# A change to a kernel

A Trainium2 kernel in Tile. Each change is traced through the code before it is run; then its result is given, and at the end why.

## The inputs

From the reference program:

~~~python
D_MODEL = 1024
BATCH = 1
SEQ = 4096
DEPTH = 1
D_MIX = D_MODEL
SWA_WIDTH = D_MIX // 2
SWA_HEAD_DIM = 64
SWA_Q_HEADS = SWA_WIDTH // SWA_HEAD_DIM
SWA_KV_HEADS = 2
SWA_GROUP = SWA_Q_HEADS // SWA_KV_HEADS
WINDOW = 128
BLOCK = 128
ROPE_THETA = 500000.0
ROT_DIM = SWA_HEAD_DIM // 4
GLA_WIDTH = D_MIX - SWA_WIDTH
GLA_HEADS = 4
GLA_DK = GLA_WIDTH // 2 // GLA_HEADS
GLA_DV = GLA_WIDTH // GLA_HEADS
GLA_RANK = 16
GLA_TAU = 16.0
GLA_CHUNK = 64
IN_SPLITS = (
    SWA_Q_HEADS * SWA_HEAD_DIM,
    SWA_KV_HEADS * SWA_HEAD_DIM,
    SWA_KV_HEADS * SWA_HEAD_DIM,
    SWA_WIDTH,
    GLA_HEADS * GLA_DK,
    GLA_HEADS * GLA_DK,
    GLA_HEADS * GLA_DV,
    GLA_WIDTH,
    GLA_RANK,
)
D_IN_PROJ = sum(IN_SPLITS)
EPS = 1e-5
ALPHA = (2 * DEPTH) ** 0.25
BETA = (8 * DEPTH) ** -0.25
kernel_name = 'hymba_swa_sink_gla_deepnorm'
_first_inputs = setup_inputs
_narrow_inputs = setup_inputs
~~~

The reference program's inputs, by name, type and shape:

~~~text
x: float32 [1, 4096, 1024]
positions: int32 [1, 4096]
w_in: float32 [1, 1024, 2832]
gla_w_gate_up: float32 [1, 16, 256]
gla_b_gate: float32 [1, 256]
attn_sinks: float32 [1, 8]
gla_norm_w: float32 [1, 128]
w_out: float32 [1, 1024, 1024]
ln_g: float32 [1, 1024]
ln_b: float32 [1, 1024]
~~~

## The kernel

This version passes the check below.

~~~python
import math
from contextlib import ExitStack
import numpy as np
import concourse.bass as bass
from concourse import mybir
from concourse._compat import with_exitstack
F32 = mybir.dt.float32
F32R = mybir.dt.float32r
I32 = mybir.dt.int32
U32 = mybir.dt.uint32
AF = mybir.ActivationFunctionType
ALU = mybir.AluOpType
AX = mybir.AxisListType
PSUM = bass.MemoryType.PSUM
DRAM = bass.MemoryType.DRAM
P = 128
D = 1024
NK = D // P
HALF = 8
THETA = 500000.0
EPS = 1e-5
ALPHA = 2.0 ** 0.25
NEG = -3.0e38
TWO_PI = 2.0 * math.pi
C1 = 6.28125
C2 = 8.0 * 2.4187564849853515625e-4
C3 = TWO_PI - C1 - C2
MAGIC = 12582912.0
INV_FREQ = [
    float(v)
    for v in (THETA ** (-np.arange(HALF, dtype=np.float64) / HALF)).astype(np.float32)
]
WA = 512 + 256 + 512
WB = 272 + 256 + 512 + 512
K_ID = 0
K_CUM = 128
K_IND = 256
K_CAUS = 258
K_END = 386
@with_exitstack
def layer_kernel(
    ctx: ExitStack,
    tc,
    xt: bass.AP,
    xn: bass.AP,
    pos: bass.AP,
    w_a: bass.AP,
    w_b: bass.AP,
    w_o: bass.AP,
    w_up: bass.AP,
    b_up: bass.AP,
    sinks: bass.AP,
    norm_w: bass.AP,
    ln_g: bass.AP,
    ln_b: bass.AP,
    cst: bass.AP,
    out: bass.AP,
):
    nc = tc.nc
    NB = xt.shape[0]
    act, dve, pool, pe, sp = nc.scalar, nc.vector, nc.gpsimd, nc.tensor, nc.sync
    cp = ctx.enter_context(tc.tile_pool(name="cp", bufs=1))
    wp = ctx.enter_context(tc.tile_pool(name="wp", bufs=1))
    xp = ctx.enter_context(tc.tile_pool(name="xp", bufs=1))
    xw = ctx.enter_context(tc.tile_pool(name="xw", bufs=2))
    ps = ctx.enter_context(tc.tile_pool(name="ps", bufs=2, space=PSUM))
    dr = ctx.enter_context(tc.tile_pool(name="dr", bufs=1, space=DRAM))
    def after(ins, earlier):
        tc.add_manual_dep(
            ins,
            earlier.name,
            mybir.DependencyInfo(mybir.DependencyClass.NoSync, mybir.DependencyReason.DATA),
            reason="table",
        )
    def bank(tag, name):
        return ps.tile([P, 512], F32, tag=tag, name=name)
    mixd = [
        [dr.tile([P, 4, P], F32, tag=f"mx{n}_{h}", name=f"mx{n}_{h}") for h in range(2)]
        for n in range(NB)
    ]
    sumd = [dr.tile([2, 256], F32, tag=f"sm{n}", name=f"sd{n}") for n in range(NB)]
    def split(hdst, ldst, src, heng, leng):
        if heng is act:
            act.copy(hdst, src)
        elif heng is pool:
            pool.tensor_scalar(hdst, src, 1.0, 1.0, ALU.mult, ALU.mult)
        else:
            heng.tensor_copy(hdst, src)
        leng.tensor_tensor(ldst, src, hdst, ALU.subtract)
    def load_chunk(ws, src, k, c0, n, slot, width):
        raw = ws.tile([P, n], F32, tag=f"wraw{n}", name=f"wraw{slot}_{k}")
        sp.dma_start(raw, src[k, :, c0 : c0 + n])
        h = wp.tile([P, width], F32R, tag=f"wh{slot}_{k}", name=f"wh{slot}_{k}")[:, :n]
        l = wp.tile([P, width], F32R, tag=f"wl{slot}_{k}", name=f"wl{slot}_{k}")[:, :n]
        return h, l, raw
    def load_group(wr, src, c0, n, slot, width, early=False):
        hs, ls = [], []
        for k in range(NK):
            raw = wr.tile([P, 512], F32, tag="wraw", name=f"wraw{slot}_{k}")
            sp.dma_start(raw[:, :n], src[k, :, c0 : c0 + n])
            h = wp.tile([P, width], F32R, tag=f"wh{slot}_{k}", name=f"wh{slot}_{k}")
            l = wp.tile([P, width], F32R, tag=f"wl{slot}_{k}", name=f"wl{slot}_{k}")
            split(h[:, :n], l[:, :n], raw[:, :n], act, dve if early or k % 2 == 0 else pool)
            hs.append(h)
            ls.append(l)
        return hs, ls
    def load_halves(wr, src, c0, slot):
        hs, ls = ([wp.tile([P, 512], F32R, tag=f"w{t}{slot}_{k}", name=f"w{t}{slot}_{k}") for k in range(NK)] for t in "hl")
        for i in range(2):
            c = slice(256 * i, 256 * i + 256)
            for k in range(0, NK, 2):
                raw = wr.tile([P, 512], F32, tag="wraw", name=f"wraw{slot}_{k}_{i}")
                for j in range(2):
                    r = raw[:, 256 * j : 256 * j + 256]
                    sp.dma_start(r, src[k + j, :, c0 + 256 * i : c0 + 256 * i + 256])
                    split(hs[k + j][:, c], ls[k + j][:, c], r, act, dve)
        return hs, ls
    xq = xp.tile([P, 4, 2, NK, P], F32R, tag="xq", name="xq")
    def rows_of(n, places=4):
        return xq[:, n % places, 0], xq[:, n % places, 1]
    def fetch_x(n):
        raws = []
        for q in range(2):
            raws.append(xw.tile([P, 4, P], F32, tag="xraw", name=f"xraw{n}_{q}"))
            sp.dma_start(raws[q], xt[n][:, 4 * q : 4 * q + 4])
        return raws
    def split_x(n, raws, heng, leng, places=4):
        h, l = rows_of(n, places)
        for q in range(2):
            s = slice(4 * q, 4 * q + 4)
            split(h[:, s], l[:, s], raws[q], heng, leng)
            yield h, l
    def load_x(n, heng, leng, places):
        for x in split_x(n, fetch_x(n), heng, leng, places):
            pass
        return x
    def project(dst, x, wg, n, k0=0, k1=NK):
        hs, ls = wg
        for k in range(k0, k1):
            a, b = x[0][:, k, :], x[1][:, k, :]
            pe.matmul(dst[:, :n], a, hs[k][:, :n], start=(k == 0), stop=False)
            pe.matmul(dst[:, :n], a, ls[k][:, :n], start=False, stop=False)
            pe.matmul(dst[:, :n], b, hs[k][:, :n], start=False, stop=(k == NK - 1))
    def project_turned(dst, x, wg, cols, k0=0, k1=NK):
        hs, ls = wg
        for k in range(k0, k1):
            a, b = (x[:, :, i, k, :] for i in range(2))
            for i, c in enumerate(cols):
                o = dst[:, 256 * i : 256 * i + 256]
                c = slice(c * P, (c + 1) * P)
                pe.matmul(o, hs[k][:, c], a, start=(k == 0 and i == 0), stop=False)
                pe.matmul(o, hs[k][:, c], b, start=False, stop=False)
                pe.matmul(o, ls[k][:, c], a, start=False, stop=(k == NK - 1 and i == 1))
    with ExitStack() as pa:
        e1 = pa.enter_context(tc.tile_pool(name="e1", bufs=1))
        wr = pa.enter_context(tc.tile_pool(name="wra", bufs=3))
        with ExitStack() as pstart:
            ws = pstart.enter_context(tc.tile_pool(name="wrs", bufs=8))
            wz = pstart.enter_context(tc.tile_pool(name="wz", bufs=1))
            zero = wz.tile([P, 512], F32, tag="zero", name="zero")
            warm = wz.tile([P, 512], F32R, tag="warm", name="warm")
            dve.memset(zero, 0.0)
            dve.tensor_copy(warm, zero)
            pw = bank("c", "warm")
            for i in range(11):
                pe.matmul(pw, warm[:, :P], warm, start=(i == 0), stop=(i == 10))
            raws, xs = [], []
            for m in range(2):
                xs.append(rows_of(m))
            w = []
            for c in range(4):
                s = slice(2 * c, 2 * c + 2)
                for m in range(2):
                    raws.append(ws.tile([P, 2, P], F32, tag="xr2", name=f"xraw{m}_{c}"))
                    sp.dma_start(raws[-1], xt[m][:, s])
                    w.append(load_chunk(ws, w_a, 2 * c + m, 0, 512, 0, 512))
            w += [load_chunk(ws, w_a, k, 512, 256, 1, 272) for k in range(NK)]
            posi = wz.tile([P, NB], I32, tag="posi", name="posi")
            sp.dma_start(posi, pos)
            for c in range(4):
                s = slice(2 * c, 2 * c + 2)
                for m in range(2):
                    split(xs[m][0][:, s], xs[m][1][:, s], raws[2 * c + m], act, dve)
                    split(*w[2 * c + m], act, dve)
            for h, l, raw in w[8:16]:
                split(h, l, raw, act, dve)
            posf = wz.tile([P, NB], F32, tag="posf", name="posf")
            dve.tensor_copy(posf, posi)
            freq = wz.tile([P, HALF], F32, tag="freq", name="freq")
            for i, f in enumerate(INV_FREQ):
                pool.memset(freq[:, i : i + 1], f)
            cosT = e1.tile([P, NB, 2, HALF], F32, tag="cosT", name="cosT")
            sinT = e1.tile([P, NB, 2, HALF], F32, tag="sinT", name="sinT")
            ang = wz.tile([P, NB, HALF], F32, tag="ang", name="ang")
            t1 = wz.tile([P, NB, HALF], F32, tag="t1", name="t1")
            dve.tensor_tensor(
                ang,
                posf.unsqueeze(2).to_broadcast([P, NB, HALF]),
                freq.unsqueeze(1).to_broadcast([P, NB, HALF]),
                ALU.mult,
            )
            dve.tensor_scalar(t1, ang, 1.0 / TWO_PI, MAGIC, ALU.mult, ALU.add)
            dve.tensor_scalar(t1, t1, MAGIC, None, ALU.subtract)
            for c in (C1, C2, C3):
                dve.scalar_tensor_tensor(ang, t1, -c, ang, ALU.mult, ALU.add)
            dve.tensor_scalar(ang, ang, math.pi, -math.pi, ALU.min, ALU.max)
            dve.scalar_tensor_tensor(t1, ang, -1.0, ang, ALU.mult, ALU.max)
            dve.tensor_scalar(t1, t1, -1.0, math.pi / 2, ALU.mult, ALU.add)
            for r in range(2):
                act.activation(sinT[:, :, r, :], ang, AF.Sin)
                act.activation(cosT[:, :, r, :], t1, AF.Sin)
            wq, wkv = (([h for h, _, _ in w[i : i + 8]], [l for _, l, _ in w[i : i + 8]]) for i in (0, 8))
        e2 = pa.enter_context(tc.tile_pool(name="e2", bufs=2))
        a1 = pa.enter_context(tc.tile_pool(name="a1", bufs=1))
        a2 = pa.enter_context(tc.tile_pool(name="a2", bufs=2))
        a4 = pa.enter_context(tc.tile_pool(name="a4", bufs=4))
        cs = cp.tile([P, K_END], F32, tag="cs", name="cs")
        sp.dma_start(cs, cst[:, :K_END])
        ident = cs[:, K_ID : K_ID + P]
        cum = cp.tile([P, P], F32R, tag="cum", name="cum")
        act.copy(cum, cs[:, K_CUM : K_CUM + P])
        caus = cs[:, K_CAUS : K_CAUS + P].bitcast(U32)
        snk = a1.tile([P, 8], F32, tag="snk", name="snk")
        nsnk = a1.tile([P, 8], F32, tag="nsnk", name="nsnk")
        sp.dma_start(snk, sinks.partition_broadcast(P))
        dve.tensor_scalar(nsnk, snk, -1.0, None, ALU.mult)
        upt = e1.tile([P, P], F32, tag="upt", name="upt")
        dve.tensor_tensor(upt, cs[:, K_CAUS : K_CAUS + P], ident, ALU.subtract)
        upper = upt.bitcast(U32)
        neg = e1.tile([P, 1], F32, tag="neg", name="neg")
        pool.memset(neg, NEG)
        wur = cp.tile([P, 256], F32, tag="wur", name="wur")
        pool.memset(wur, 0.0)
        for i in range(4):
            sp.dma_start(wur[32 * i : 32 * i + 16, :], w_up)
            if i % 2 == 0:
                sp.dma_start(wur[32 * i + 16 : 32 * i + 17, :], b_up)
        wuh = cp.tile([P, 256], F32R, tag="wuh", name="wuh")
        act.copy(wuh, wur)
        dve.tensor_tensor(wuh[64:, :], wur[64:, :], wuh[64:, :], ALU.subtract)
        nrm = cp.tile([P, P], F32, tag="nrm", name="nrm")
        sp.dma_start(nrm, norm_w.partition_broadcast(P))
        r4 = [cp.tile([P, 4, 32], F32R, tag=f"r4{i}", name=f"r4{i}") for i in range(2)]
        for i in range(2):
            pool.memset(r4[i].bitcast(F32), 0.0)
            pool.memset(r4[i][:, 0:4:2, 16:17].bitcast(F32), 1.0)
        kd = e1.tile([P, 2, 2, 4, P], F32R, tag="kd", name="kd")
        pool.memset(kd[:, :, :, 3, :].bitcast(F32), 0.0)
        v0 = a4.tile([P, 2, P], F32R, tag="vv", name="vz")
        pool.memset(v0.bitcast(F32), 0.0)
        vvs = {-1: v0}
        tanh = [None]
        def swapped(n):
            return n % 4 < (n - 1) % 4
        def a_q(n, pq):
            qk = e2.tile([P, 10, 64], F32, tag="qk", name=f"qk{n}")
            act.copy(qk[:, :8, :].rearrange("p h d -> p (h d)"), pq)
            return qk
        def a_kv(n, pkv, qk):
            act.copy(qk[:, 8:, :].rearrange("p h d -> p (h d)"), pkv[:, :P])
            cosb = cosT[:, n].rearrange("p a b -> p (a b)").unsqueeze(1).to_broadcast([P, 10, 16])
            sinb = sinT[:, n].rearrange("p a b -> p (a b)").unsqueeze(1).to_broadcast([P, 10, 16])
            ra = e1.tile([P, 10, 16], F32, tag="ra", name=f"ra{n}")
            rb = e1.tile([P, 10, 16], F32, tag="rb", name=f"rb{n}")
            dve.tensor_tensor(ra, qk[:, :, 0:16], cosb, ALU.mult)
            dve.tensor_tensor(rb, qk[:, :, 0:16], sinb, ALU.mult)
            dve.tensor_tensor(qk[:, :, 0:8], ra[:, :, 0:8], rb[:, :, 8:16], ALU.subtract)
            dve.tensor_tensor(qk[:, :, 8:16], ra[:, :, 8:16], rb[:, :, 0:8], ALU.add)
            kk = e2.tile([P, 2, 2, 64], F32, tag="kk", name=f"kk{n}")
            dve.tensor_copy(kk, qk[:, 8:, :].unsqueeze(2).to_broadcast([P, 2, 2, 64]))
            vv = a4.tile([P, 2, P], F32R, tag="vv", name=f"vv{n}")
            vs = vv.rearrange("p a (b d) -> p (a b) d", b=2)
            vin = pkv[:, P : 2 * P].rearrange("p (a d) -> p a d", a=2)
            act.copy(vs[:, 0:4:3, :], vin)
            dve.tensor_tensor(vs[:, 1:3, :], vin, vs[:, 0:4:3, :], ALU.subtract)
            vvs[n] = vv
            return kk
        def a_turn_k(n, kk):
            cur = n % 4
            tk = bank("tp", f"tk{n}")
            for kv in range(2):
                pe.transpose(tk[:, kv * P : (kv + 1) * P], kk[:, kv].rearrange("p a d -> p (a d)"), ident)
            tkv = tk[:, : 2 * P].rearrange("p (a s) -> p a s", a=2)
            act.copy(kd[:, :, 0, cur, :], tkv)
            dve.tensor_tensor(kd[:, :, 1, cur, :], tkv, kd[:, :, 0, cur, :], ALU.subtract)
        def a_turn_q(n, qk):
            tq = bank("tp", f"tq{n}")
            for j in range(4):
                pe.transpose(
                    tq[:, j * P : (j + 1) * P],
                    qk[:, 2 * j : 2 * j + 2, :].rearrange("p h d -> p (h d)"),
                    ident,
                )
            qs = e1.tile([P, 8, P], F32R, tag="qs", name=f"qs{n}")
            tqv = tq.rearrange("p (j s) -> p j s", j=4)
            act.copy(qs[:64, :4, :], tqv[:64])
            dve.tensor_tensor(qs[64:, :4, :], tqv[:64], qs[:64, :4, :], ALU.subtract)
            act.copy(qs[:64, 4:, :], tqv[64:])
            dve.tensor_tensor(qs[64:, 4:, :], tqv[64:], qs[:64, 4:, :], ALU.subtract)
            return qs
        sgs = {}
        def a_gate(n, pg):
            if n % 2 == 0:
                sgs[n] = sgs[n + 1] = a2.tile([P, 4, 2, P], F32, tag="sg", name=f"sg{n}")
            sg = sgs[n][:, 2 * (n % 2) : 2 * (n % 2) + 2].rearrange("p j m s -> p (j m s)")
            tanh[0] = act.activation(sg, pg, AF.Tanh, scale=0.5)
            dve.scalar_tensor_tensor(sg, sg, 1.0, pg, ALU.add, ALU.mult)
        def a_scores(n, qs):
            cur, prv = n % 4, (n - 1) % 4
            lo, hi = min(cur, prv), max(cur, prv)
            ci = 0 if swapped(n) else 1
            mx = a2.tile([P, 8], F32, tag="mx", name=f"mx{n}")
            ngm = a2.tile([P, 8], F32, tag="ngm", name=f"ngm{n}")
            den = a2.tile([P, 8], F32, tag="den", name=f"den{n}")
            es = a2.tile([P, 8], F32, tag="es", name=f"es{n}")
            rec = a2.tile([P, 8], F32, tag="rec", name=f"rec{n}")
            upb = upper.unsqueeze(1).to_broadcast([P, 2, P])
            pn = []
            for g in range(2):
                gs = slice(4 * g, 4 * g + 4)
                sc = []
                for h2 in range(2):
                    psc = bank("cd"[g], f"psc{n}_{g}_{h2}")
                    for e in range(2):
                        h = 4 * g + 2 * h2 + e
                        o = psc[:, e * 256 : (e + 1) * 256]
                        for hl in range(2):
                            pe.matmul(
                                o,
                                qs[:, h, :],
                                kd[:, g, hl, lo : hi + 1 : hi - lo, :],
                                start=(hl == 0),
                                stop=(hl == 1),
                            )
                    v = psc.rearrange("p (e b s) -> p e b s", e=2, b=2)
                    dve.copy_predicated(v[:, :, ci, :], upb, neg.unsqueeze(2).to_broadcast([P, 2, P]) if n == 0 else v[:, :, 1 - ci, :])
                    h = 4 * g + 2 * h2
                    dve.tensor_reduce(mx[:, h : h + 2], v[:, :, ci, :], axis=AX.X, op=ALU.max)
                    sc += [v[:, e, ci, :] for e in range(2)]
                    if h2 == 0:
                        yield
                dve.scalar_tensor_tensor(ngm[:, gs], mx[:, gs], -0.125, nsnk[:, gs], ALU.mult, ALU.min)
                dve.tensor_tensor(es[:, gs], ngm[:, gs], snk[:, gs], ALU.add)
                pr = a2.tile([P, 4, P], F32, tag="pr", name=f"pr{n}_{g}")
                for i in range(4):
                    h = 4 * g + i
                    act.activation(
                        pr[:, i], sc[i], AF.Exp, bias=ngm[:, h : h + 1], scale=0.125, accum_out=den[:, h : h + 1]
                    )
                act.activation(es[:, gs], es[:, gs], AF.Exp)
                dve.tensor_tensor(den[:, gs], den[:, gs], es[:, gs], ALU.add)
                dve.reciprocal(rec[:, gs], den[:, gs])
                dve.tensor_tensor(pr, pr, rec[:, gs].unsqueeze(2).to_broadcast([P, 4, P]), ALU.mult)
                pn.append(pr)
                yield pn
        def a_out(n, pn):
            att = a1.tile([P, 512], F32, tag="att", name=f"att{n}")
            tmp = a1.tile([P, 512], F32, tag="tmp", name=f"tmp{n}")
            pos_ = [bank("d", f"po{n}_{g}") for g in range(2)]
            parts = {}
            def turn(g):
                pt = bank("tp", f"pt{n}_{g}")
                for i in range(4):
                    pe.transpose(pt[:, i * P : (i + 1) * P], pn[g][:, i], ident)
                hl = a2.tile([P, 2, 4, P], F32, tag="hl", name=f"hl{n}_{g}")
                ptv = pt.rearrange("p (h s) -> p h s", h=4)
                hr = hl[:, 0].bitcast(F32R)
                act.copy(hr, ptv)
                dve.tensor_tensor(hl[:, 1].bitcast(F32R), ptv, hr, ALU.subtract)
                for i in range(2):
                    for b in range(2):
                        sg_ = 1 - 2 * b
                        o = a1.tile([P, 4, P], F32R, tag=f"p{b}{i}", name=f"p{b}{i}_{n}_{g}")
                        pool.affine_select(
                            o,
                            hl[:, i],
                            [[0, 4], [sg_, P]],
                            ALU.is_gt if b else ALU.is_ge,
                            0.0,
                            base=0,
                            channel_multiplier=-sg_,
                        )
                        parts[g, b, i] = o
            def mul(g):
                po = pos_[g]
                for i in range(2):
                    for b in range(2):
                        pe.matmul(
                            po,
                            vvs[n - b][:, g, :],
                            parts.pop((g, b, i)).rearrange("p h s -> p (h s)"),
                            start=(b == 0 and i == 0),
                            stop=(b == 1 and i == 1),
                        )
                m, c = (slice(0, 64), slice(64, 128)) if g == 0 else (slice(64, 128), slice(0, 64))
                act.copy(tmp[m], po[c])
                dve.tensor_tensor(att[m], po[m], tmp[m], ALU.add)
            turn(0)
            yield
            turn(1)
            yield
            mul(0)
            yield
            mul(1)
            yield
            dve.scalar_tensor_tensor(
                att.rearrange("p (j s) -> p j s", j=4),
                att.rearrange("p (j s) -> p j s", j=4),
                0.5,
                sgs[n][:, :, n % 2, :],
                ALU.mult,
                ALU.mult,
            )
            sp.dma_start(mixd[n][0].rearrange("p a s -> p (a s)"), att)
            yield
        scores, wb, qks, kks = None, {}, {}, {}
        for n in range(NB):
            last = n == NB - 1
            raws = fetch_x(n + 2) if 0 < n < NB - 2 else None
            both = n in (0, NB - 2)
            group = [n, n + 1] if both else [] if n in (1, NB - 1) else [n]
            pqs = [bank("pj", f"pq{m}") for m in group]
            for i in range(4):
                for m, pq in zip(group, pqs):
                    project(pq, xs[m], wq, 512, 2 * i, 2 * i + 2)
                if scores:
                    pn = next(scores)
            for m, pq in zip(group, pqs):
                qks[m] = a_q(m, pq)
            if n == NB - 2:
                wb["v"] = load_group(wr, w_b, 528, 512, 0, 512)
            for m in group:
                pkv = bank("tp" if n == 0 else "pj", f"pkv{m}")
                project(pkv, xs[m], wkv, 256)
                kks[m] = a_kv(m, pkv, qks[m])
            if n == 0:
                wg = load_halves(wr, w_a, 768, 2)
                raws = fetch_x(2)
            if n == NB - 2:
                wb["q"] = load_group(wr, w_b, 0, 272, 1, 272)
            if n == 2:
                wb["k"] = load_group(wr, w_b, 272, 256, 3, 256)
            po = a_out(n - 1, pn) if n > 0 else iter(())
            pg = bank("pj", f"pg{n}")
            next(po, None)
            parts = split_x(n + 2, raws, pool, dve) if raws else iter(())
            cols = (0, 1) if n % 2 == 0 else (2, 3)
            xpair = xq[:, n // 2 % 2 * 2 : n // 2 % 2 * 2 + 2]
            project_turned(pg, xpair, wg, cols, 0, 3)
            next(po, None)
            project_turned(pg, xpair, wg, cols, 3, 6)
            next(po, None)
            next(parts, None)
            a_turn_k(n, kks[n])
            project_turned(pg, xpair, wg, cols, 6, 7)
            qs = a_turn_q(n, qks[n])
            xs.extend(parts)
            project_turned(pg, xpair, wg, cols, 7, 8)
            next(po, None)
            if last:
                bx_next = load_x(0, pool, dve, 2)
                wb["g"] = load_group(wr, w_b, 1040, 512, 2, 512)
            a_gate(n, pg)
            next(po, None)
            scores = a_scores(n, qs)
        for pn in scores:
            pass
        for _ in a_out(NB - 1, pn):
            pass
    table = act.preload_act_table_set("natural_log_exp_and_others")
    after(table.ins, tanh[0].ins)
    def log_(dst, src, **kw):
        after(act.activation(dst, src, AF.Ln, **kw).ins, table.ins)
    with ExitStack() as pb:
        wr = pb.enter_context(tc.tile_pool(name="wrb", bufs=3))
        f1 = pb.enter_context(tc.tile_pool(name="f1", bufs=1))
        f2 = pb.enter_context(tc.tile_pool(name="f2", bufs=2))
        b1 = pb.enter_context(tc.tile_pool(name="b1", bufs=1))
        b2 = pb.enter_context(tc.tile_pool(name="b2", bufs=2))
        am = [b1.tile([P, 4, P], F32, tag=f"am{i}", name=f"am{i}") for i in range(2)]
        diag = [
            [xq[:, 2 + i, t // 2, 4 * (t % 2) : 4 * (t % 2) + 4].rearrange("p (j a) s -> p j a s", j=2) for i in range(2)]
            for t in range(4)
        ]
        qbh, qbl, sbh, sbl = diag
        for i in range(2):
            for t in (qbh, qbl, sbh, sbl):
                pool.memset(t[i].bitcast(F32), 0.0)
            pool.memset(am[i], 0.0)
        causb = caus.unsqueeze(1).to_broadcast([P, 4, P])
        B = [dict() for _ in range(NB)]
        def b_qr(n, pq):
            rin = pq[:, 256:272].unsqueeze(1).to_broadcast([P, 2, 16])
            act.copy(r4[n % 2][:, 0:4:2, :16], rin)
            dve.tensor_tensor(r4[n % 2][:, 1:4:2, :16], rin, r4[n % 2][:, 0:4:2, :16], ALU.subtract)
            q = f1.tile([P, 256], F32, tag="q", name=f"bqs{n}")
            act.mul(q, pq[:, :256], 0.125)
            B[n]["q"] = q
        def b_turn_r(n):
            tr = bank("tp", f"tr{n}")
            pe.transpose(tr[:, :P], r4[n % 2].rearrange("p a b -> p (a b)").bitcast(F32), ident)
            rT = f2.tile([P, P], F32R, tag="rT", name=f"rT{n}")
            act.copy(rT, tr[:, :P])
            B[n]["rT"] = rT
        def b_decay(n):
            pz = bank("d", f"pz{n}")
            pe.matmul(pz[:, :256], B[n]["rT"], wuh, start=True, stop=True)
            la = f1.tile([P, 256], F32, tag="la", name=f"la{n}")
            lt = f1.tile([P, 256], F32, tag="lt", name=f"lt{n}")
            act.activation(lt, pz[:, :256], AF.Abs)
            act.activation(lt, lt, AF.Exp, scale=-1.0)
            log_(lt, lt, bias=1.0)
            dve.scalar_tensor_tensor(la, pz[:, :256], 0.0, lt, ALU.min, ALU.subtract)
            B[n]["raw"] = la
            lah = f2.tile([P, 256], F32R, tag="lah", name=f"lah{n}")
            lal = f2.tile([P, 256], F32R, tag="lal", name=f"lal{n}")
            split(lah, lal, la, act, dve)
            B[n]["la"] = lah, lal
        def b_sums(n):
            lah, lal = B[n]["la"]
            pc = bank("d", f"pc{n}")
            pe.matmul(pc[:, :256], cum[:, :P], lah, start=True, stop=False)
            pe.matmul(pc[:, :256], cum[:, :P], lal, start=False, stop=True)
            r0 = f1.tile([P, 256], F32, tag="r0", name=f"r0{n}")
            r1 = f1.tile([P, 256], F32, tag="r1", name=f"r1{n}")
            dve.tensor_tensor(r0[0:32], B[n]["raw"][0:32], pc[0:32, :256], ALU.subtract)
            act.copy(r1[96:], pc[96:, :256])
            sp.dma_start(sumd[n][0:1, :], r0[0:1, :])
            sp.dma_start(sumd[n][1:2, :], r1[127:128, :])
            sm = b2.tile([P, 2, 2], F32, tag="sm", name=f"sm{n}")
            with nc.allow_non_contiguous_dma(reason="one row to one column"):
                sp.dma_start(sm, sumd[n].rearrange("r (j p) -> p r j", p=P))
            B[n]["sm"] = sm
            ee = f1.tile([P, 256], F32, tag="ee", name=f"ee{n}")
            ff = f1.tile([P, 256], F32, tag="ff", name=f"ff{n}")
            act.activation(ff, pc[:, :256], AF.Exp, scale=-1.0 / 16.0)
            act.activation(ee, pc[:, :256], AF.Exp, scale=1.0 / 16.0)
            B[n]["ff"] = ff
            qp = f1.tile([P, 256], F32, tag="qp", name=f"qp{n}")
            pool.tensor_tensor(qp, B[n]["q"], ee, ALU.mult)
            B[n]["qp"] = qp
        def b_state(n):
            if n == 0:
                return
            st, e = B[n - 1]["tot"], n % 2
            dd = b2.tile([P, 2], F32, tag="dd", name=f"dd{n}")
            dve.tensor_tensor(dd, B[n]["sm"][:, 0, :], B[n - 1]["sm"][:, 1, :], ALU.add)
            act.activation(dd, dd, AF.Exp, scale=1.0 / 16.0)
            B[n]["dd"] = dd
            s_new = b2.tile([P, 2, P], F32, tag="st", name=f"st{n}")
            for j in range(2):
                dve.tensor_scalar(s_new[:, j, :], st[:, j, :], B[n]["dd"][:, j : j + 1], None, ALU.mult)
            B[n]["st"] = s_new
            for a in range(2):
                rows = slice(64 * a, 64 * a + 64)
                act.copy(sbh[e][rows, :, a, :], s_new[rows])
                pool.tensor_tensor(
                    sbl[e][rows, :, a, :], s_new[rows], sbh[e][rows, :, a, :], ALU.subtract
                )
        def b_k(n, pk):
            kp = f1.tile([P, 256], F32, tag="kp", name=f"kp{n}")
            dve.tensor_tensor(kp, pk[:, :256], B[n]["ff"], ALU.mult)
            B[n]["kp"] = kp
        def b_turn(n):
            kp, qp, e = B[n]["kp"], B[n]["qp"], n % 2
            tp = bank("tp", f"tb{n}")
            for j in range(2):
                pe.transpose(tp[:, j * P : (j + 1) * P], qp[:, j * P : (j + 1) * P], ident)
            for j in range(2):
                pe.transpose(tp[:, (2 + j) * P : (3 + j) * P], kp[:, j * P : (j + 1) * P], ident)
            th = b2.tile([P, 4, P], F32R, tag="th", name=f"bth{n}")
            tl = b2.tile([P, 4, P], F32R, tag="tl", name=f"btl{n}")
            split(th, tl, tp.rearrange("p (a s) -> p a s", a=4), act, dve)
            for a in range(2):
                rows = slice(64 * a, 64 * a + 64)
                act.copy(qbh[e][rows, :, a, :], th[rows, :2, :])
                dve.tensor_copy(qbl[e][rows, :, a, :], tl[rows, :2, :])
            kph = b2.tile([P, 256], F32R, tag="kph", name=f"kph{n}")
            kpl = b2.tile([P, 256], F32R, tag="kpl", name=f"kpl{n}")
            split(kph, kpl, kp, act, pool)
            B[n]["t"], B[n]["kh"] = (th, tl), (kph, kpl)
        def b_attn(n):
            e = n % 2
            th, tl = B[n]["t"]
            pat = bank("c", f"pat{n}")
            for j in range(2):
                o = pat[:, j * 256 : (j + 1) * 256]
                qh_ = qbh[e][:, j].rearrange("p a s -> p (a s)")
                ql_ = qbl[e][:, j].rearrange("p a s -> p (a s)")
                pe.matmul(o, th[:, 2 + j, :], qh_, start=True, stop=False)
                pe.matmul(o, th[:, 2 + j, :], ql_, start=False, stop=False)
                pe.matmul(o, tl[:, 2 + j, :], qh_, start=False, stop=True)
            dve.copy_predicated(am[e], causb, pat.rearrange("p (h s) -> p h s", h=4))
            ah = b1.tile([P, 4, P], F32R, tag="ah", name=f"ah{n}")
            al = b1.tile([P, 4, P], F32R, tag="al", name=f"al{n}")
            split(ah, al, am[e], act, dve)
            B[n]["a"] = ah, al
        def b_update(n):
            kph, kpl = B[n]["kh"]
            vv = B[n]["v"]
            pu = bank("d", f"pu{n}")
            for j in range(2):
                o = pu[:, j * 256 : (j + 1) * 256]
                js = slice(j * P, (j + 1) * P)
                vh, vl = (vv[:, 2 * j : 2 * j + 2, i, :] for i in range(2))
                pe.matmul(o, kph[:, js], vh, start=True, stop=False)
                pe.matmul(o, kph[:, js], vl, start=False, stop=False)
                pe.matmul(o, kpl[:, js], vh, start=False, stop=True)
            tot = b2.tile([P, 2, P], F32, tag="tot", name=f"tot{n}")
            puv = pu.rearrange("p (j a v) -> p j a v", j=2, a=2)
            for a in range(2):
                rows = slice(64 * a, 64 * a + 64)
                if n > 0:
                    dve.tensor_tensor(tot[rows], puv[rows, :, a, :], B[n]["st"][rows], ALU.add)
                else:
                    dve.tensor_copy(tot[rows], puv[rows, :, a, :])
            B[n]["tot"] = tot
        def b_split_v(n, pv):
            vv = f2.tile([P, 4, 2, P], F32R, tag="vv", name=f"bvv{n}")
            split(vv[:, :, 0, :], vv[:, :, 1, :], pv.rearrange("p (h v) -> p h v", h=4), act, dve)
            B[n]["v"] = vv
        def b_gate(n, pg):
            gs = b1.tile([P, 512], F32, tag="gs", name=f"gs{n}")
            gw = b2.tile([P, 4, P], F32, tag="gw", name=f"gw{n}")
            act.activation(gs, pg, AF.Abs)
            act.activation(gs, gs, AF.Exp, scale=-1.0)
            log_(gs, gs, bias=1.0)
            dve.scalar_tensor_tensor(gs, pg, 0.0, gs, ALU.min, ALU.subtract)
            act.activation(gs, gs, AF.Exp)
            dve.tensor_tensor(
                gw,
                pg.rearrange("p (h v) -> p h v", h=4),
                nrm.unsqueeze(1).to_broadcast([P, 4, P]),
                ALU.mult,
            )
            pool.tensor_tensor(gw, gw, gs.rearrange("p (h v) -> p h v", h=4), ALU.mult)
            B[n]["gw"] = gw
        def b_out(n):
            e = n % 2
            (th, tl), (ah, al), vv = B[n]["t"], B[n]["a"], B[n]["v"]
            om = b1.tile([P, 4, P], F32, tag="om", name=f"om{n}")
            for j in range(2):
                po = bank("c", f"bo{n}_{j}").rearrange("p (a i v) -> p a i v", a=2, i=2)
                for a in range(2):
                    h = 2 * j + a
                    pe.matmul(po[:, a], ah[:, h, :], vv[:, h], start=(a == 0), stop=False)
                for a in range(2):
                    h = 2 * j + a
                    pe.matmul(
                        po[:, a, 0], al[:, h, :], vv[:, h, 0], start=False, stop=(n == 0 and a == 1)
                    )
                if n > 0:
                    o = po[:, :, 0, :]
                    sh_ = sbh[e][:, j].rearrange("p a v -> p (a v)")
                    sl_ = sbl[e][:, j].rearrange("p a v -> p (a v)")
                    pe.matmul(o, th[:, j, :], sh_, start=False, stop=False)
                    pe.matmul(o, th[:, j, :], sl_, start=False, stop=False)
                    pe.matmul(o, tl[:, j, :], sh_, start=False, stop=True)
                oj = om[:, 2 * j : 2 * j + 2, :]
                act.copy(oj, po[:, :, 1, :])
                dve.tensor_tensor(oj, po[:, :, 0, :], oj, ALU.add)
            sq = b1.tile([P, 4, P], F32, tag="gs", name=f"sq{n}")
            ms = b2.tile([P, 4], F32, tag="ms", name=f"ms{n}")
            rs = b2.tile([P, 4], F32, tag="rs", name=f"rs{n}")
            nt = b2.tile([P, 4], F32, tag="nt", name=f"nt{n}")
            act.activation(sq, om, AF.Square)
            dve.tensor_reduce(ms, sq, axis=AX.X, op=ALU.add)
            rsqrt_eps(act, dve, log_, ms, rs, nt, 1.0 / P)
            og = b1.tile([P, 512], F32, tag="og", name=f"og{n}")
            for h in range(4):
                hs = slice(h * P, (h + 1) * P)
                dve.scalar_tensor_tensor(
                    og[:, hs], om[:, h, :], rs[:, h : h + 1], B[n]["gw"][:, h, :], ALU.mult, ALU.mult
                )
            B[n]["og"] = og
        def b_store(n):
            og = B[n]["og"]
            to = bank("tp", f"to{n}")
            for h in range(4):
                hs = slice(h * P, (h + 1) * P)
                pe.transpose(to[:, hs], og[:, hs], ident)
            mb = b1.tile([P, 512], F32, tag="mb", name=f"mb{n}")
            act.copy(mb, to)
            sp.dma_start(mixd[n][1].rearrange("p a s -> p (a s)"), mb)
            B[n].clear() if n + 1 >= NB else None
        wo = [None, None]
        for n in range(NB):
            x, last = bx_next, n == NB - 1
            if not last:
                bx_next = load_x(n + 1, pool, dve, 2)
            pq = bank("pj", f"bq{n}")
            project(pq, x, wb["q"], 272, 0, 4)
            if n > 0:
                b_attn(n - 1)
                b_state(n - 1)
            project(pq, x, wb["q"], 272, 4, NK)
            b_qr(n, pq)
            pv = bank("pj", f"bv{n}")
            project(pv, x, wb["v"], 512, 0, 1)
            if n > 0:
                b_update(n - 1)
            project(pv, x, wb["v"], 512, 1, 2)
            b_turn_r(n)
            project(pv, x, wb["v"], 512, 2, 4)
            if n > 0:
                b_out(n - 1)
            project(pv, x, wb["v"], 512, 4, 5)
            b_decay(n)
            project(pv, x, wb["v"], 512, 5, NK)
            b_split_v(n, pv)
            if last:
                wo[0] = load_group(wr, w_o, 0, 512, 0, 512)
            pk = bank("pj", f"bk{n}")
            project(pk, x, wb["k"], 256)
            pg = bank("c", f"bg{n}")
            project(pg, x, wb["g"], 512, 0, 2)
            b_sums(n)
            b_k(n, pk)
            if n > 0:
                b_store(n - 1)
            project(pg, x, wb["g"], 512, 2, 6)
            b_turn(n)
            project(pg, x, wb["g"], 512, 6, NK)
            b_gate(n, pg)
            if last:
                wo[1] = load_group(wr, w_o, 512, 512, 2, 512)
        b_attn(NB - 1)
        b_state(NB - 1)
        b_update(NB - 1)
        b_out(NB - 1)
        b_store(NB - 1)
    with ExitStack() as pcx:
        c1 = pcx.enter_context(tc.tile_pool(name="c1", bufs=1))
        c2 = pcx.enter_context(tc.tile_pool(name="c2", bufs=2))
        lg = c1.tile([P, D], F32, tag="lg", name="lg")
        lb = c1.tile([P, D], F32, tag="lb", name="lb")
        sp.dma_start(lg, ln_g.partition_broadcast(P))
        sp.dma_start(lb, ln_b.partition_broadcast(P))
        for n in range(NB):
            raws = []
            for q in range(2):
                raws.append(xw.tile([P, 4, P], F32, tag="xraw", name=f"mr{n}_{q}"))
                sp.dma_start(raws[q], mixd[n][q])
            xr = c2.tile([P, D], F32, tag="xr", name=f"xr{n}")
            sp.dma_start(xr, xn[n * P : (n + 1) * P, :])
            mh, ml = rows_of(n)
            for q in range(2):
                s = slice(4 * q, 4 * q + 4)
                split(mh[:, s], ml[:, s], raws[q], act, dve)
            y = c2.tile([P, D], F32, tag="y", name=f"y{n}")
            st = c2.tile([P, 2, 6], F32, tag="st", name=f"cst{n}")
            mv = c2.tile([P, 2], F32, tag="mv", name=f"mv{n}")
            for i in range(2):
                s = slice(512 * i, 512 * i + 512)
                py = bank(("pj", "tp")[n % 2], f"py{n}_{i}")
                project(py, (mh, ml), wo[i], 512)
                dve.scalar_tensor_tensor(y[:, s], xr[:, s], ALPHA, py, ALU.mult, ALU.add)
                dve.bn_stats(st[:, i, :], y[:, s])
            dve.bn_aggr(mv, st.rearrange("p a b -> p (a b)"))
            rs = c2.tile([P, 1], F32, tag="rs", name=f"crs{n}")
            nt = c2.tile([P, 1], F32, tag="nt", name=f"cnt{n}")
            rsqrt_eps(act, dve, log_, mv[:, 1:2], rs, nt, 1.0)
            rows = slice(n * P, (n + 1) * P)
            if n == NB - 1:
                for i in range(2):
                    s = slice(512 * i, 512 * i + 512)
                    dve.scalar_tensor_tensor(y[:, s], y[:, s], mv[:, 0:1], lg[:, s], ALU.subtract, ALU.mult)
                    dve.scalar_tensor_tensor(y[:, s], y[:, s], rs, lb[:, s], ALU.mult, ALU.add)
                    sp.dma_start(out[rows, s], y[:, s])
                break
            nb_ = c2.tile([P, 1], F32, tag="nb", name=f"nb{n}")
            dve.scalar_tensor_tensor(nb_, mv[:, 0:1], -1.0, rs, ALU.mult, ALU.mult)
            act.activation(y, y, AF.Identity, bias=nb_, scale=rs)
            pool.tensor_tensor(y, y, lg, ALU.mult)
            dve.tensor_tensor(y, y, lb, ALU.add)
            sp.dma_start(out[rows, :], y)
def rsqrt_eps(act, dve, log_, ms, rs, nt, scale):
    dve.tensor_scalar(ms, ms, scale, EPS, ALU.mult, ALU.add)
    log_(rs, ms)
    act.activation(rs, rs, AF.Exp, scale=-0.5)
    dve.tensor_tensor(nt, rs, rs, ALU.mult)
    dve.scalar_tensor_tensor(nt, nt, -0.5, ms, ALU.mult, ALU.mult)
    dve.scalar_tensor_tensor(rs, nt, 1.5, rs, ALU.add, ALU.mult)
def constants():
    q = np.arange(P)[:, None]
    k = np.arange(P)[None, :]
    neg = np.float32(NEG)
    prev = np.where(k > q, np.float32(0), neg).astype(np.float32)
    cur = np.where(k <= q, np.float32(0), neg).astype(np.float32)
    none = np.full((P, P), neg, np.float32)
    ident = np.eye(P, dtype=np.float32)
    j, i = q, k
    cum = np.where((i >= 64) & (j >= 64) & (j <= i), 1.0, 0.0) - np.where(
        (i < 64) & (j > i) & (j < 64), 1.0, 0.0
    )
    ind = np.stack([np.arange(P) < 64, np.arange(P) >= 64], 1)
    caus = j <= i
    return np.concatenate(
        [ident, cum, ind, caus, prev, cur, cur, prev, cur, none], axis=1
    ).astype(np.float32)
def layout(x, positions, w_in, gla_w_gate_up, gla_b_gate, attn_sinks, gla_norm_w, w_out, ln_g, ln_b):
    f = lambda a: np.asarray(a)
    x = f(x)[0]
    nb = x.shape[0] // P
    xt = np.ascontiguousarray(x.reshape(nb, P, NK, P).transpose(0, 3, 2, 1))
    w = f(w_in)[0]
    o = np.cumsum([0, 512, 128, 128, 512, 256, 256, 512, 512, 16])
    part = [w[:, o[i] : o[i + 1]] for i in range(9)]
    pair = lambda t: t.reshape(t.shape[0], 2, 4, 64).transpose(0, 2, 1, 3).reshape(t.shape[0], 512)
    rows = lambda t: np.ascontiguousarray(t.reshape(NK, P, t.shape[1]))
    w_a = rows(np.concatenate([pair(part[0]), part[1], part[2], pair(part[3])], axis=1))
    w_b = rows(np.concatenate([part[4], part[8], part[5], part[6], part[7]], axis=1))
    wo = f(w_out)[0]
    wo = np.concatenate([pair(wo[:512].T).T, wo[512:]], axis=0)
    return {
        "xt": xt,
        "xn": np.ascontiguousarray(x),
        "pos": np.ascontiguousarray(f(positions)[0].reshape(nb, P).T),
        "w_a": w_a,
        "w_b": w_b,
        "w_o": rows(np.ascontiguousarray(wo)),
        "w_up": f(gla_w_gate_up)[0],
        "b_up": f(gla_b_gate),
        "sinks": f(attn_sinks)[0],
        "norm_w": f(gla_norm_w)[0],
        "ln_g": f(ln_g)[0],
        "ln_b": f(ln_b)[0],
        "cst": constants(),
    }
def kernel(**inputs):
    import concourse.bacc as _bacc
    import concourse.tile as _tile
    from concourse.bass_utils import run_bass_kernel_spmd as _run
    nc = _bacc.Bacc("TRN2", target_bir_lowering=False, num_devices=1)
    arrays, args = {}, []
    for name, a in layout(**inputs).items():
        a = np.ascontiguousarray(a)
        arrays[f"in_{name}_dram"] = a
        args.append(
            nc.dram_tensor(f"in_{name}_dram", a.shape, mybir.dt.from_np(a.dtype), kind="ExternalInput").ap()
        )
    seq = arrays["in_xn_dram"].shape[0]
    args.append(nc.dram_tensor("out_0_dram", (seq, D), F32, kind="ExternalOutput").ap())
    with _tile.TileContext(nc) as tc:
        layer_kernel(tc, *args)
    r = _run(nc, [arrays], core_ids=[0])
    return r.results[0]["out_0_dram"].reshape(1, seq, D)
~~~

## The check

Each version is built for the chip and then run in the instruction-level simulator with its race detector on. The run must end, and the outputs must be finite and agree with the reference within bounds. A version can fail by a data race, a semaphore race, a deadlock, NaN or inf, wrong values, a read of memory that it has not written, or a refusal by the build. The simulator fills memory that was never written with NaN and refuses most reads of bytes that still belong to an earlier tile. Tile gives a tile its slot at its first write; tiles of one tag take their slots in the order in which the code first writes them, while other ready work may be reordered; a deadlock over slots is found when the kernel is built. The race detector takes semaphore waits and drains, with what follows from them, as order. Queue order serves between TensorE's matmuls and transposes, except in the row-tile case below; on another engine it does not order a compute instruction's write after an earlier compute instruction's read, whatever the distance. It also counts as data races, when nothing orders them, two engines on one PSUM bank and 32-partition quadrant, reads included; two matmuls from different row tiles of one tiling mode into one bank and quadrant; and two Pool instructions in which different Q7 cores both read or both write the same 16 partitions, the cores being counted from each operand's start partition. A wait on an engine's compute instruction covers its earlier compute instructions. Most reads of SBUF or PSUM bytes last written under another tensor's name are refused, padding included.

## Change 1, to the kernel above

~~~diff
--- before.py
+++ after.py
@@ -62,7 +62,7 @@
     cp = ctx.enter_context(tc.tile_pool(name="cp", bufs=1))
     wp = ctx.enter_context(tc.tile_pool(name="wp", bufs=1))
     xp = ctx.enter_context(tc.tile_pool(name="xp", bufs=1))
-    xw = ctx.enter_context(tc.tile_pool(name="xw", bufs=2))
+    xw = ctx.enter_context(tc.tile_pool(name="xw", bufs=6))
     ps = ctx.enter_context(tc.tile_pool(name="ps", bufs=2, space=PSUM))
     dr = ctx.enter_context(tc.tile_pool(name="dr", bufs=1, space=DRAM))
     def after(ins, earlier):
@@ -93,10 +93,10 @@
         h = wp.tile([P, width], F32R, tag=f"wh{slot}_{k}", name=f"wh{slot}_{k}")[:, :n]
         l = wp.tile([P, width], F32R, tag=f"wl{slot}_{k}", name=f"wl{slot}_{k}")[:, :n]
         return h, l, raw
-    def load_group(wr, src, c0, n, slot, width, early=False):
+    def load_group(src, c0, n, slot, width, early=False):
         hs, ls = [], []
         for k in range(NK):
-            raw = wr.tile([P, 512], F32, tag="wraw", name=f"wraw{slot}_{k}")
+            raw = xw.tile([P, 512], F32, tag="raw", name=f"wraw{slot}_{k}")
             sp.dma_start(raw[:, :n], src[k, :, c0 : c0 + n])
             h = wp.tile([P, width], F32R, tag=f"wh{slot}_{k}", name=f"wh{slot}_{k}")
             l = wp.tile([P, width], F32R, tag=f"wl{slot}_{k}", name=f"wl{slot}_{k}")
@@ -104,12 +104,12 @@
             hs.append(h)
             ls.append(l)
         return hs, ls
-    def load_halves(wr, src, c0, slot):
+    def load_halves(src, c0, slot):
         hs, ls = ([wp.tile([P, 512], F32R, tag=f"w{t}{slot}_{k}", name=f"w{t}{slot}_{k}") for k in range(NK)] for t in "hl")
         for i in range(2):
             c = slice(256 * i, 256 * i + 256)
             for k in range(0, NK, 2):
-                raw = wr.tile([P, 512], F32, tag="wraw", name=f"wraw{slot}_{k}_{i}")
+                raw = xw.tile([P, 512], F32, tag="raw", name=f"wraw{slot}_{k}_{i}")
                 for j in range(2):
                     r = raw[:, 256 * j : 256 * j + 256]
                     sp.dma_start(r, src[k + j, :, c0 + 256 * i : c0 + 256 * i + 256])
@@ -118,22 +118,24 @@
     xq = xp.tile([P, 4, 2, NK, P], F32R, tag="xq", name="xq")
     def rows_of(n, places=4):
         return xq[:, n % places, 0], xq[:, n % places, 1]
-    def fetch_x(n):
+    def fetch_x(n, heng, places=4):
         raws = []
         for q in range(2):
-            raws.append(xw.tile([P, 4, P], F32, tag="xraw", name=f"xraw{n}_{q}"))
-            sp.dma_start(raws[q], xt[n][:, 4 * q : 4 * q + 4])
+            s = slice(4 * q, 4 * q + 4)
+            raws.append(xw.tile([P, 512], F32, tag="raw", name=f"xraw{n}_{q}").rearrange("p (k s) -> p k s", k=4))
+            sp.dma_start(raws[q], xt[n][:, s])
+            if heng is pool:
+                pool.tensor_scalar(rows_of(n, places)[0][:, s], raws[q], 1.0, 1.0, ALU.mult, ALU.mult)
         return raws
-    def split_x(n, raws, heng, leng, places=4):
+    def rest_x(n, raws, q, places=4):
         h, l = rows_of(n, places)
+        s = slice(4 * q, 4 * q + 4)
+        return dve.tensor_tensor(l[:, s], raws[q], h[:, s], ALU.subtract)
+    def load_x(n, places):
+        raws = fetch_x(n, pool, places)
         for q in range(2):
-            s = slice(4 * q, 4 * q + 4)
-            split(h[:, s], l[:, s], raws[q], heng, leng)
-            yield h, l
-    def load_x(n, heng, leng, places):
-        for x in split_x(n, fetch_x(n), heng, leng, places):
-            pass
-        return x
+            rest_x(n, raws, q, places)
+        return rows_of(n, places)
     def project(dst, x, wg, n, k0=0, k1=NK):
         hs, ls = wg
         for k in range(k0, k1):
@@ -153,7 +155,6 @@
                 pe.matmul(o, ls[k][:, c], a, start=False, stop=(k == NK - 1 and i == 1))
     with ExitStack() as pa:
         e1 = pa.enter_context(tc.tile_pool(name="e1", bufs=1))
-        wr = pa.enter_context(tc.tile_pool(name="wra", bufs=3))
         with ExitStack() as pstart:
             ws = pstart.enter_context(tc.tile_pool(name="wrs", bufs=8))
             wz = pstart.enter_context(tc.tile_pool(name="wz", bufs=1))
@@ -249,7 +250,7 @@
         v0 = a4.tile([P, 2, P], F32R, tag="vv", name="vz")
         pool.memset(v0.bitcast(F32), 0.0)
         vvs = {-1: v0}
-        tanh = [None]
+        tanh, hl_last, qs_last = [None], [None], [None]
         def swapped(n):
             return n % 4 < (n - 1) % 4
         def a_q(n, pq):
@@ -296,7 +297,7 @@
             act.copy(qs[:64, :4, :], tqv[:64])
             dve.tensor_tensor(qs[64:, :4, :], tqv[:64], qs[:64, :4, :], ALU.subtract)
             act.copy(qs[:64, 4:, :], tqv[64:])
-            dve.tensor_tensor(qs[64:, 4:, :], tqv[64:], qs[:64, 4:, :], ALU.subtract)
+            qs_last[0] = dve.tensor_tensor(qs[64:, 4:, :], tqv[64:], qs[:64, 4:, :], ALU.subtract)
             return qs
         sgs = {}
         def a_gate(n, pg):
@@ -366,7 +367,7 @@
                 ptv = pt.rearrange("p (h s) -> p h s", h=4)
                 hr = hl[:, 0].bitcast(F32R)
                 act.copy(hr, ptv)
-                dve.tensor_tensor(hl[:, 1].bitcast(F32R), ptv, hr, ALU.subtract)
+                hl_last[0] = dve.tensor_tensor(hl[:, 1].bitcast(F32R), ptv, hr, ALU.subtract)
                 for i in range(2):
                     for b in range(2):
                         sg_ = 1 - 2 * b
@@ -416,50 +417,55 @@
         scores, wb, qks, kks = None, {}, {}, {}
         for n in range(NB):
             last = n == NB - 1
-            raws = fetch_x(n + 2) if 0 < n < NB - 2 else None
+            raws = fetch_x(n + 2, pool) if 0 < n < NB - 2 else None
             both = n in (0, NB - 2)
             group = [n, n + 1] if both else [] if n in (1, NB - 1) else [n]
             pqs = [bank("pj", f"pq{m}") for m in group]
             for i in range(4):
                 for m, pq in zip(group, pqs):
-                    project(pq, xs[m], wq, 512, 2 * i, 2 * i + 2)
+                    project(pq, xs[m], wq, 512, (0, 3, 5, 7)[i], (3, 5, 7, 8)[i])
                 if scores:
                     pn = next(scores)
             for m, pq in zip(group, pqs):
                 qks[m] = a_q(m, pq)
             if n == NB - 2:
-                wb["v"] = load_group(wr, w_b, 528, 512, 0, 512)
+                wb["v"] = load_group(w_b, 528, 512, 0, 512)
             for m in group:
                 pkv = bank("tp" if n == 0 else "pj", f"pkv{m}")
                 project(pkv, xs[m], wkv, 256)
                 kks[m] = a_kv(m, pkv, qks[m])
             if n == 0:
-                wg = load_halves(wr, w_a, 768, 2)
-                raws = fetch_x(2)
+                wg = load_halves(w_a, 768, 2)
+                raws = fetch_x(2, pool)
             if n == NB - 2:
-                wb["q"] = load_group(wr, w_b, 0, 272, 1, 272)
+                wb["q"] = load_group(w_b, 0, 272, 1, 272)
             if n == 2:
-                wb["k"] = load_group(wr, w_b, 272, 256, 3, 256)
+                wb["k"] = load_group(w_b, 272, 256, 3, 256)
             po = a_out(n - 1, pn) if n > 0 else iter(())
             pg = bank("pj", f"pg{n}")
-            next(po, None)
-            parts = split_x(n + 2, raws, pool, dve) if raws else iter(())
             cols = (0, 1) if n % 2 == 0 else (2, 3)
             xpair = xq[:, n // 2 % 2 * 2 : n // 2 % 2 * 2 + 2]
-            project_turned(pg, xpair, wg, cols, 0, 3)
+            project_turned(pg, xpair, wg, cols, 0, 1)
+            next(po, None)
+            project_turned(pg, xpair, wg, cols, 1, 3)
             next(po, None)
             project_turned(pg, xpair, wg, cols, 3, 6)
             next(po, None)
-            next(parts, None)
+            if raws:
+                ins = rest_x(n + 2, raws, 0)
+                if n > 0:
+                    after(ins.ins, hl_last[0].ins)
             a_turn_k(n, kks[n])
             project_turned(pg, xpair, wg, cols, 6, 7)
             qs = a_turn_q(n, qks[n])
-            xs.extend(parts)
+            if raws:
+                after(rest_x(n + 2, raws, 1).ins, qs_last[0].ins)
+                xs.append(rows_of(n + 2))
             project_turned(pg, xpair, wg, cols, 7, 8)
             next(po, None)
             if last:
-                bx_next = load_x(0, pool, dve, 2)
-                wb["g"] = load_group(wr, w_b, 1040, 512, 2, 512)
+                bx_next = load_x(0, 2)
+                wb["g"] = load_group(w_b, 1040, 512, 2, 512)
             a_gate(n, pg)
             next(po, None)
             scores = a_scores(n, qs)
@@ -472,7 +478,6 @@
     def log_(dst, src, **kw):
         after(act.activation(dst, src, AF.Ln, **kw).ins, table.ins)
     with ExitStack() as pb:
-        wr = pb.enter_context(tc.tile_pool(name="wrb", bufs=3))
         f1 = pb.enter_context(tc.tile_pool(name="f1", bufs=1))
         f2 = pb.enter_context(tc.tile_pool(name="f2", bufs=2))
         b1 = pb.enter_context(tc.tile_pool(name="b1", bufs=1))
@@ -687,7 +692,7 @@
         for n in range(NB):
             x, last = bx_next, n == NB - 1
             if not last:
-                bx_next = load_x(n + 1, pool, dve, 2)
+                bx_next = load_x(n + 1, 2)
             pq = bank("pj", f"bq{n}")
             project(pq, x, wb["q"], 272, 0, 4)
             if n > 0:
@@ -709,7 +714,7 @@
             project(pv, x, wb["v"], 512, 5, NK)
             b_split_v(n, pv)
             if last:
-                wo[0] = load_group(wr, w_o, 0, 512, 0, 512)
+                wo[0] = load_group(w_o, 0, 512, 0, 512)
             pk = bank("pj", f"bk{n}")
             project(pk, x, wb["k"], 256)
             pg = bank("c", f"bg{n}")
@@ -723,7 +728,7 @@
             project(pg, x, wb["g"], 512, 6, NK)
             b_gate(n, pg)
             if last:
-                wo[1] = load_group(wr, w_o, 512, 512, 2, 512)
+                wo[1] = load_group(w_o, 512, 512, 2, 512)
         b_attn(NB - 1)
         b_state(NB - 1)
         b_update(NB - 1)
@@ -739,7 +744,7 @@
         for n in range(NB):
             raws = []
             for q in range(2):
-                raws.append(xw.tile([P, 4, P], F32, tag="xraw", name=f"mr{n}_{q}"))
+                raws.append(xw.tile([P, 512], F32, tag="raw", name=f"mr{n}_{q}").rearrange("p (k s) -> p k s", k=4))
                 sp.dma_start(raws[q], mixd[n][q])
             xr = c2.tile([P, D], F32, tag="xr", name=f"xr{n}")
             sp.dma_start(xr, xn[n * P : (n + 1) * P, :])
~~~

### Trace

1. Hunks in order.
- Pool `xw` goes from `bufs=2` to `bufs=6`.
- `load_group` and `load_halves` lose `wr` and take raws from `xw`, tag `raw`, [P,512] F32.
- `fetch_x` also issues the Pool copy into the high half of `xq`. `split_x` becomes `rest_x` (DVE subtraction), and `load_x` uses both.
- Pool `wra` is removed.
- `hl_last` and `qs_last` record DVE instructions.
- The phase A loop changes: `pq` steps are (0,3),(3,5),(5,7),(7,8), gate steps are 0-1,1-3,3-6,6-7,7-8, and `rest_x` gets manual edges.
- Pool `wrb` is removed and its callers are adjusted.
- Phase C raws take tag `raw`, viewed as [P,4,P].

2. Does it fit in SBUF? `xw` grows from 4096 to 6·2048 = 12288 bytes per partition, and `wra`/`wrb` gave back 3·2048 = 6144, so phases A and B grow by 2048. The sum in bytes, each tile rounded up to 32:
- `cp`: 1568 (cs) + 512 + 1024 + 1024 + 512 + 1024 = 5664.
- `wp`: slot 0 32768, slot 1 16·1088 = 17408, slot 2 32768, slot 3 16·1024 = 16384; together 99328.
- `xp` 32768, `xw` 12288. Base: 150048.
- `e1`: cosT 2048, sinT 2048, upt 512, neg 32, kd 8192, ra 640, rb 640, qs 4096 = 18208.
- `e2`: 2·(2560+1024) = 7168.
- `a1`: 64 + 4096 + 8192 = 12352.
- `a2`: 2·(4096+160+2048+4096) = 20800.
- `a4`: 4·1024 = 4096.

Phase A totals 212672. The SBUF page of the Trainium skill gives 224 KiB less a 16 KiB descriptor scratch, thus 212992. It fits with 320 bytes to spare. Small unseen constants of the builder would have to stay within that, and the printed lines do not show them.

3. The other phases. The start has base + e1 + `wrs` 8·(2048+1024+1024) = 32768 + `wz` 6432 = 207456. Phase B has f1 9216, f2 13312, b1 16384, b2 20800, so 150048 + 59712 = 209760. Phase C adds 8192 + 16768 to the base. All are under 212992.

4. Can tag `raw` deadlock? Now x raws and weight raws share six slots in code order.
- n=0: `load_halves` writes 8 tiles, each freed by ACT and DVE splits into fresh `wh2_k`. Then `fetch_x(2)` takes two, freed by `rest_x(2,…)`.
- n=1: `fetch_x(3)` follows and can use the other four slots.
- n=2: `fetch_x(4)` holds two until late in the trip, and `load_group(w_b, 272, 256, 3, 256)` runs its 8 tiles through the four left. Its destinations `wh3_k` are new, so each split frees its raw without needing `rest_x`.

5. Do the held x raws wait on a later raw? `rest_x(n+2, raws, 0)` waits on `hl_last` from `turn(1)` of block n-1 and on the Pool copy. `rest_x(…, 1)` waits on `qs_last` of block n. These need `pn`, `kks[n]`, `qks[n]` and the transposes, none of which reads a later `raw` tile. A middle trip such as n=10 holds two raws for block 12, then n=11 takes two more; six suffice.

6. The tail of phase A. At n=30, `raws` is None. `wb["v"]` writes `wh0_k`, which waits for the last `wq` use, `project(pq, xs[m], wq…)` of blocks 30 and 31. Block 31 was fetched at n=29, earlier in the tag, so no cycle forms. `wb["q"]` waits for `wkv` used just above. At n=31, `load_x(0, 2)` comes after all gate steps, and `wb["g"]` waits for `wg`, last read by step 7-8 of the same trip. In phase B `wo[0]` follows `project(pv…)`, and `wo[1]` follows `project(pg…)`; phase C's `mr` tiles come after both. Each wait points backwards.

7. Does the hoisted Pool write destroy live x? `fetch_x(n+2, pool)` writes `xq` place (n+2)%4, which is block n-2's. For n=10 that is place 0, of block 8; pair (8,9) was last read by the gate at n=9, issued before. The gate at n=10 reads `xq[:, 2:4]`. For n=11, place 1 (block 9) is written while the gate reads 2:4 again. For n=1 place 3 is new; n=29 writes place 3 while its gate reads 0:2. The writes follow the old readers in program order, so Tile puts a WAR wait there.

8. Is anything read before being written? Gate n=2 reads places 2 and 3: block 2 finished at n=0, block 3 by `rest_x` at n=1. `xs.append(rows_of(n + 2))` runs at n=0..29, giving indices 2..31, as `xs[m]` needs. `load_x(0,2)` fills place 0, and B's later calls places 0 and 1, apart from `diag` in 2 and 3. `raw[:, :n]` with n=272 is read only as far as it is written.

9. Manual edges. `hl_last[0]` is set by the second `next(po, None)`, before `rest_x` at n>0; the n=0 call is guarded by `if n > 0`. `qs_last[0]` is set in `a_turn_q` just before. Both ends are DVE instructions and the earlier one is traced first. A NoSync edge only fixes queue order; no data passes from `hl` or `qs` to `rest_x`, whose own data (raw, high half) keep their tracked dependencies.

10. PSUM. `pq` steps cover k 0..7 with start at k=0 and stop at k=7; the four `next(scores)` match four yields. Gate steps also cover 0..7, and the five `next(po)` calls keep the order turn, turn, mul, mul, store. `pg` now opens before `turn(0)`, but that uses `tp`, a different bank. Its one start clears the bank at k=0, i=0; later matmuls in other banks leave its bits alone. In `pj`, `pg0` waits for `a_q` to free `pq0`, which depends on nothing later.

11. Pool legality and races. The copy is SBUF to SBUF, F32 to F32R, 128 partitions from 0, the same operation `split` issued. Its neighbours `affine_select` touch `hl` and `p{b}{i}`, other bytes. In phase B the `sbl` writes lie in places 2 and 3, the copies in 0 and 1. A raw is freed only after Pool and DVE both read it, so the next DMA waits on both.

12. Names. Every call of `load_group`, `load_halves`, `fetch_x`, `load_x` has the new arguments, and no `split_x` or phase-level `wr` remains. The rearranged raw [P,4,P] matches `xt[n][:, s]` and `mixd[n][q]`.

13. Weighing. No fault was found. The riskiest new access is the early Pool write into `xq`, closed by `(n+2) % 4` lying outside the pair in `xpair`. The remaining doubt is the 320-byte margin in phase A. The forecast is that the version should pass.

Verdict before the run: it passes the check (chance of passing: 86 in 100).

### Result

The version passed the check. It also gave the right result on a Trainium2 chip.

## Why change 1 passed

A near version read memory that it had not written, or went out of bounds:

~~~text
RuntimeError: Attempt to read data for psum tensor pg0_607 (id: 6) accessed memory that's potentially conflicting with
  - pq0_401 (line 76, id: 2)
~~~

From that version to this one:

~~~diff
--- before.py
+++ after.py
@@ -444,7 +444,7 @@
             po = a_out(n - 1, pn) if n > 0 else iter(())
             pg = bank("pj", f"pg{n}")
-            next(po, None)
             cols = (0, 1) if n % 2 == 0 else (2, 3)
             xpair = xq[:, n // 2 % 2 * 2 : n // 2 % 2 * 2 + 2]
+            project_turned(pg, xpair, wg, cols, 0, 1)
             next(po, None)
             project_turned(pg, xpair, wg, cols, 1, 3)
~~~

The easiest place to break is the gate's cut into steps. In `project_turned`, the flag `start=(k == 0 and i == 0)` is raised once per gate, by the first matmul of k=0. The line `project_turned(pg, xpair, wg, cols, 0, 1)` supplies it before `project_turned(pg, xpair, wg, cols, 1, 3)`.

The near version lacked that line. Its gate began at k=1, so every matmul into `pg` had `start=False`, and the k=0 term was missing. By the PSUM page of the Trainium skill, a matmul without the start flag adds wherever the bit is set, so it depends on what is already in the bank.

`pg0` takes over the bank of `pq0`: tag `pj` has two slots, `pq0` and `pq1` fill them at n=0, and `pkv` uses `tp` there. The message names this pair: a read for `pg0_607` conflicting with `pq0_401`. The refused access is likely the first k=1 matmul.

With k=0 present, that one start clears the whole 2 KiB bank's bits over the quadrants written, so the other half (i=1, also `start=False`) overwrites. The near version on a chip: not run; by that page it would give wrong sums, with no error.

The trace in hindsight. Step 10 decided it: gate steps "cover 0..7", one start falls at k=0, i=0, and `pg0` follows `pq0` in `pj`. Step 13 instead named the early Pool write into `xq` as riskiest, though the near run broke at the gate's start.

Step 11 is false as worded: "A raw is freed only after Pool and DVE both read it". That holds for the x raws that `fetch_x` loads. Raws of `load_halves` and phase C are read by ACT and DVE, those of `load_group` by ACT and either DVE or Pool.

The space sums recount to 212672 of 212992, a margin of 320. Step 2 left unseen builder constants open; the passed check settles that the version fits.

To carry over. When an accumulation is cut into differently sized steps, check that the steps still cover every k from 0, because the only start flag, which clears the written bits that the bank's earlier tile left (not its data), sits on the first one.
